# A change to a kernel

A Trainium2 kernel in Tile. Each change is traced through the code before it is run; then its result is given, and at the end why.

## The inputs

From the reference program:

~~~python
D_MODEL = 1024
BATCH = 1
SEQ = 512
DEPTH = 2
GRID_W = 64
CTX_LEN = 256
HEAD_DIM = 64
NA_HEADS = 8
NA_WIDTH = NA_HEADS * HEAD_DIM
WIN_R = 8
WIN_C = 16
GQA_Q_HEADS = 8
GQA_KV_HEADS = 2
GQA_GROUP = GQA_Q_HEADS // GQA_KV_HEADS
GQA_WIDTH = GQA_Q_HEADS * HEAD_DIM
GQA_KV_WIDTH = GQA_KV_HEADS * HEAD_DIM
Q_BLOCK = 128
ROPE_THETA = 10000.0
ROT_AXIS = HEAD_DIM // 2
EPS = 1e-6
SPLIT_SIZES = (NA_WIDTH, NA_WIDTH, GQA_KV_WIDTH, GQA_KV_WIDTH,
               NA_WIDTH, GQA_WIDTH, NA_WIDTH, GQA_WIDTH, D_MODEL, D_MODEL)
KV_COLS = 2 * NA_WIDTH + 2 * GQA_KV_WIDTH
IN_COLS = sum(SPLIT_SIZES)
kernel_name = "hybrid_na_gqa_prefix_dit"
_drawn_inputs = setup_inputs
def setup_inputs(seed: int = 0) -> dict:
    key = jax.random.key(seed)
    ks = jax.random.split(key, 16)
    f32 = jnp.float32
    nrm = lambda k, shape, s: jax.random.normal(k, shape, f32) * s
    return {
        "x": nrm(ks[0], (BATCH, SEQ, D_MODEL), 1.0),
        "c": nrm(ks[1], (BATCH, D_MODEL), 1.0),
        "ctx": nrm(ks[2], (BATCH, CTX_LEN, D_MODEL), 1.0),
        "c_ctx": nrm(ks[3], (D_MODEL,), 1.0),
        "w_ada": nrm(ks[4], (DEPTH, D_MODEL, 3 * D_MODEL), D_MODEL ** -0.5),
        "b_ada": nrm(ks[5], (DEPTH, 3 * D_MODEL), 0.02),
        "norm_g": 1.0 + nrm(ks[6], (DEPTH, D_MODEL), 0.05),
        "w_in": nrm(ks[7], (DEPTH, D_MODEL, IN_COLS), D_MODEL ** -0.5),
        "q_norm_a": 1.0 + nrm(ks[8], (DEPTH, HEAD_DIM), 0.05),
        "k_norm_a": 1.0 + nrm(ks[9], (DEPTH, HEAD_DIM), 0.05),
        "q_norm_b": 1.0 + nrm(ks[10], (DEPTH, HEAD_DIM), 0.05),
        "k_norm_b": 1.0 + nrm(ks[11], (DEPTH, HEAD_DIM), 0.05),
        "rpb": nrm(ks[12], (DEPTH, NA_HEADS, 2 * WIN_R - 1, 2 * WIN_C - 1), 0.1),
        "w_o_a": nrm(ks[13], (DEPTH, NA_WIDTH, D_MODEL), NA_WIDTH ** -0.5),
        "w_o_b": nrm(ks[14], (DEPTH, GQA_WIDTH, D_MODEL), GQA_WIDTH ** -0.5),
        "w_out": nrm(ks[15], (DEPTH, D_MODEL, D_MODEL), D_MODEL ** -0.5),
    }
def setup_inputs(seed=0):
    import zlib
    import numpy as np
    out = dict(_drawn_inputs(seed))
    spreads = {}
    factors = {'b_ada': 3.645,
     'norm_g': 3.98,
     'q_norm_a': 8.0,
     'k_norm_a': 8.0,
     'q_norm_b': 8.0,
     'k_norm_b': 8.0,
     'rpb': 8.0}
    for name, (base, spread) in spreads.items():
        noise = np.random.default_rng([zlib.crc32(name.encode()), seed]).standard_normal(out[name].shape)
        drawn = base * np.exp(spread * noise) if base else spread * noise
        out[name] = __import__('jax').numpy.asarray(drawn.astype(out[name].dtype))
    for name, factor in factors.items():
        out[name] = (out[name] * factor).astype(out[name].dtype)
    return out
~~~

## The kernel

This version passes the check below. Parts that the changes do not touch are left out, as marked.

~~~python
from contextlib import ExitStack
import concourse.bass as bass
import concourse.tile as tile
from concourse import mybir
from concourse._compat import with_exitstack
F32 = mybir.dt.float32
F32R = mybir.dt.float32r
BF16 = mybir.dt.bfloat16
AF = mybir.ActivationFunctionType
ALU = mybir.AluOpType
AX = mybir.AxisListType.X
DM = 1024
NLAT = 512
NCTX = 256
NTOK = NLAT + NCTX
HD = 64
GRID_W = 64
ROWS = 8
# ... lines 19 to 30 stand in the diff
XB, RX = 6, 2
C_AK, C_AV, C_BKV, C_AQ, C_BQ, C_AZ, C_BZ, C_GA, C_GB = (
    0, 512, 1024, 1280, 1792, 2304, 2816, 3328, 4352)
def R(ap):
    return ap.bitcast(F32R)
def F(ap):
    return ap.bitcast(F32)
@with_exitstack
def hybrid_kernel(es: ExitStack, tc, x, ctx, cvec, w_ada, w_ada0, small, gvec, w_in, w_o_a, w_o_b, w_out,
                  bias_int, bias_edge, rope, ident_d, out):
    nc = tc.nc
    V, S, G, T = nc.vector, nc.scalar, nc.gpsimd, nc.tensor
    cp = es.enter_context(tc.tile_pool(name="cp", bufs=1))
    bigp = es.enter_context(tc.tile_pool(name="bigp", bufs=9))
    wp = es.enter_context(tc.tile_pool(name="wp", bufs=8))
    sp = es.enter_context(tc.tile_pool(name="sp", bufs=3))
    ztp = es.enter_context(tc.tile_pool(name="ztp", bufs=2))
    drp = es.enter_context(tc.tile_pool(name="drp", bufs=1, space=bass.MemoryType.DRAM))
    uid = [0]
    def nm(s):
        uid[0] += 1
        return f"{s}_{uid[0]}"
    def big(name):
        return bigp.tile([128, 3072], F32, tag="big", name=nm(name))
    pm = {}
    def ps_pool(stack, kind, bufs, cols):
        pool = tc.tile_pool(name=nm("ps" + kind), bufs=bufs, space=bass.MemoryType.PSUM, reuse_waits="tile")
        pm[kind] = (stack.enter_context(pool), cols)
    ps_pool(es, "f", 1, 512)
    ps_pool(es, "t", 2, 512)
    es.callback(lambda: pm["es"].close())
    def open_ps(x=0, **kinds):
        if "es" in pm:
            pm["es"].close()
        pm["es"] = ExitStack()
        pm["n"], pm["i"] = x + 1, 0
        if x:
            kinds["x"] = (x, 512)
        for kind, (bufs, cols) in kinds.items():
            ps_pool(pm["es"], kind, bufs, cols)
    def psw(n=512, kind="w"):
        if kind == "w":
            kind = "f" if pm["i"] % pm["n"] == 0 else "x"
            pm["i"] += 1
        pool, cols = pm[kind]
        return pool.tile([128, cols], F32, tag=kind, name=nm("ps" + kind))[:, :n]
# ... lines 77 to 88 left out
    open_ps(x=5)
# ... lines 90 to 101 left out
    def load_x(t):
        xt = npool.tile([128, DM], F32, tag="x", name=nm("x"), bufs=XB)
        nc.sync.dma_start(xt, x_src(t))
        xts0.append(xt)
# ... lines 106 to 108 left out
    G.memset(ehalf, -0.5)
    cth = stp.tile([16, 128], F32, name="cth")
    S.activation(cth, crow, AF.Tanh, scale=0.5)
    csl = stp.tile([16, 128], F32, name="csl")
    V.scalar_tensor_tensor(csl, cth, 1.0, crow, ALU.add, ALU.mult)
# ... lines 114 to 118 left out
    pt = psw(16, "t")
    T.transpose(pt, csl, ident[0:16, 0:16])
    V.tensor_copy(scol[:, :, 0:2], pt.rearrange("p (v k) -> p k v", v=2))
    gcol = cp.tile([128, 68], F32, name="gcol")
    pt = psw(68, "t")
    T.transpose(pt, stg, ident[0:68, 0:68])
    V.tensor_copy(gcol, pt)
    bsc = cp.tile([128, 2, 8], F32, name="bsc")
    V.tensor_scalar(bsc, gcol[:, 0:32].rearrange("p (l a k) -> p l a k", l=2, a=2)[:, :, 1, :], 1.0, None, ALU.add)
# ... lines 128 to 131 left out
        return wp.tile([128, 512], F32, tag="raw", name=nm("raw"), bufs=3)
    def mod_finish(l, sums, k0, k1):
# ... lines 134 to 136 left out
        V.tensor_tensor(sh, sums[:, 0].rearrange("p k v -> p v k"), row(gcol[:, 16 * l + k0:16 * l + k1]), ALU.add)
        V.tensor_tensor(sc, sums[:, 1].rearrange("p k v -> p v k"), row(bsc[:, l, k0:k1]), ALU.add)
        V.tensor_tensor(sc, sc, row(g32[:, l, k0:k1]), ALU.mult)
    def ada_load(q, pool):
        ws = []
        for h in range(2):
# ... lines 143 to 145 left out
            ws.append(w)
        return ws
    def ada_part(q, ws, pool):
        pt = psw(512, "t")
        for h, w in enumerate(ws):
            for j in range(4):
                T.matmul(pt[32 * j:32 * j + 32], scol[:, 4 * h + j, :], w[:, j, :], start=h == 0, stop=h == 1)
        row = pool.tile([128, 512], F32, tag="row", name=nm("row"), bufs=1)
        S.copy(row, pt)
        pt = psw(512, "t")
        for f in range(4):
            T.transpose(pt[:, 128 * f:128 * f + 128], row[:, 128 * f:128 * f + 128], ident)
        sums = pool.tile([128, 2, 2, 2], F32, tag="sums", name=nm("sums"))
        V.tensor_reduce(sums.rearrange("p a f v -> p (a f) v"),
                        pt.rearrange("p (f j v) -> p f v j", f=4, j=4)[:, :, 0:2, :], AX, ALU.add)
        mod_finish(0, sums, 2 * q, 2 * q + 2)
    def ada_steps(l, tiles, halves, nv, pool):
        cb = {}
        def load(h):
            cb[h] = pool.tile([128, 2, 512], F32, tag="cb", name=nm("cb"), bufs=1)
            for v in range(nv):
                src = cd[8 * v + 4 * h:8 * v + 4 * h + 4].rearrange("k p -> (k p)").unsqueeze(0)
                nc.sync.dma_start(cb[h][:, v, :], src.to_broadcast([128, 512]))
        def load_tile(h, i):
            cb["w"] = pool.tile([128, 512], F32, tag="rawb", name=nm("rawb"), bufs=2)
            nc.sync.dma_start(cb["w"], w_ada[l, h, i])
        def dot(h, i, v):
            if v == 0:
                load_tile(h, i)
            w = cb["w"]
            o = w if v == nv - 1 else pool.tile([128, 512], BF16, tag="junk", name=nm("junk"), bufs=1)
            behind(ON_DVE, lambda: V.tensor_tensor_reduce(o, w, cb[h][:, v, :], 1.0, 0.0, ALU.mult, ALU.add,
                                                          asum[:, i, h, v:v + 1]))
        res = []
        for h in halves:
            res += [lambda h=h: load(h)] + [lambda h=h, i=i, v=v: dot(h, i, v) for i in tiles for v in range(nv)]
        return res
# ... lines 183 to 201 left out
    def make_hx(l, t, xt, hx, pool):
# ... lines 203 to 210 left out
        for h in range(2):
# ... lines 212 to 214 left out
            for k in range(4):
                kk = 4 * h + k
                S.activation(full[:, kk, :], pt[:, 128 * k:128 * k + 128], AF.Identity,
                             bias=modc[:, l, v, kk:kk + 1], scale=modc[:, l, v, 8 + kk:9 + kk])
            hi = hx[0][h].rearrange("p (k n) -> p k n", k=4)[:, :, 128 * t:128 * t + 128]
            lo = hx[1][h].rearrange("p (k n) -> p k n", k=4)[:, :, 128 * t:128 * t + 128]
# ... lines 221 to 226 left out
        S.activation(junk, xt, AF.Square, accum_out=ss)
# ... lines 228 to 235 left out
    def start_mod(k, yT, hx, cuts):
        d = yT[k // 4].rearrange("p (k n) -> p k n", k=4)[:, k % 4, :]
        hi, lo = hx_k(hx, 0, k), hx_k(hx, 1, k)
# ... lines 239 to 245 left out
    def load_w(src, col0, n, nk, lo_eng, k0=0, own=None, bufs=8):
        pool, x = (wp, "") if own is None else (own, "x")
        res = []
        for k in range(k0, k0 + nk):
            raw = raw_tile()
            nc.sync.dma_start(raw[:, :n], src[128 * k:128 * k + 128, col0:col0 + n])
            hi = pool.tile([128, 512], F32R, tag="whi" + x, name=nm("whi"), bufs=bufs)
            S.copy(hi[:, :n], raw[:, :n])
            lo = pool.tile([128, 512], F32R, tag="wlo" + x, name=nm("wlo"), bufs=bufs)
# ... lines 255 to 258 left out
    def load_w2(src, col0, nk, lo_eng):
        res = []
        for i in range(nk // 2):
# ... lines 262 to 264 left out
            hi = wp.tile([128, 512], F32R, tag="whi", name=nm("whi"), bufs=8)
            S.copy(hi, raw)
            lo = wp.tile([128, 512], F32R, tag="wlo", name=nm("wlo"), bufs=8)
# ... lines 268 to 276 left out
        T.matmul(ps, lhs[0], rhs[0], start=first, stop=False)
        T.matmul(ps, lhs[0], rhs[1], start=False, stop=False)
        T.matmul(ps, lhs[1], rhs[0], start=False, stop=last)
    def tok_mm(ps, w, n, a, t, k0, k1):
        for k in range(k0, k1):
            hi, lo = a(0, k), a(1, k)
# ... lines 283 to 285 left out
        ps = psw(n)
# ... lines 287 to 289 left out
    def chan_proj(w, f, a, n0, n1, evac):
        ps = psw(n1 - n0)
        nk = len(w)
        for k in range(nk):
            hi, lo = a(0, k), a(1, k)
# ... lines 295 to 297 left out
    def start_mods(q):
        cuts = (0, 256, 512, 768) if q == 0 else (0, 768)
# ... lines 300 to 302 left out
    hp = {"late": [], "lag": 0}
    def behind(engine, fn):
        ins = nc.cur_bb.bb.instructions
        n = len(ins)
        last = next(i.name for i in ins[::-1] if i.engine == engine)
        fn()
        for i in nc.cur_bb.bb.instructions[n:]:
            if i.engine == engine:
                tc.add_manual_dep(i, last, mybir.DependencyInfo(
                    mybir.DependencyClass.NoSync, mybir.DependencyReason.DATA), reason="program order")
                last = i.name
# ... lines 314 to 316 left out
    def run(fill, n):
        for _ in range(min(n, len(fill))):
            fill.pop(0)()
# ... lines 320 to 331 left out
    def turn(y, npair, dst, t, perm, g):
# ... lines 333 to 343 left out
        else:
            c0 = 128 * t + (64 if perm and t < 4 else 0)
# ... lines 346 to 351 left out
    def evac_na(dst, perm, g, bufs=2, copy=None):
        def f(t, ps):
            y = hp["p"].tile([128, 512], F32, tag="y", name=nm("y"), bufs=bufs)
            if copy is not None:
                copy(t)(y, ps)
                ps = y
            rs = head_rstd(ps, 8)
            mul_heads(y, ps, rs, 8)
            to_channels(y, 4, dst, t, perm, g)
        return f
    def split_v(ps, hi, lo, hi_src=None):
        S.copy(R(hi), ps)
        V.tensor_tensor(R(lo), ps, hi, ALU.subtract)
    def evac_va(dsts):
        def f(t, ps):
            d = dsts[t // 3].rearrange("p (t n) -> p t n", t=3)[:, t % 3, :]
            d = d.rearrange("p (r q d) -> p r q d", q=4, d=64)
            s = ps.rearrange("p (r e d) -> p r e d", e=2, d=64)
            hi, lo = d[:, :, 0:4:3, :], d[:, :, 1:3, :]
            split_v(s, hi, lo)
        return f
    def rope_heads(npair, ps, rs, ta, tb, dst, t):
        nh, n = 2 * npair, 128 * npair
        y = hp["p"].tile([128, 512], F32, tag="ry", name=nm("ry"), bufs=2)
        mul_heads(y[:, :n], ps, rs, nh)
        r = hp["p"].tile([128, n], F32, tag=f"rr{npair}", name=nm("rr"), bufs=4 if npair == 1 else 3)
# ... lines 378 to 380 left out
        if tb is not None:
            G.tensor_tensor(yv, yv, tb.unsqueeze(1).to_broadcast([128, nh, 64]), ALU.mult)
            rg = r[:, :n].rearrange("p (g s j) -> p g s j", s=2, j=16)
            yg = y[:, :n].rearrange("p (g s j) -> p g s j", s=2, j=16)
            V.tensor_tensor(rg, rg, yg[:, :, ::-1, :], ALU.add)
        to_channels(r, npair, dst, t, False, None)
    def layer(l, hx, nxt, mid):
        first = l == 0
        ntok = NTOK if first else NLAT
        qt = 6 if first else 4
        a_hx = lambda part, k: hx_k(hx, part, k)
        spans = [(0, 512), (512, 768)] if first else [(0, 512)]
        W = w_in[l]
        nv = 2 if first else 1
        def gate_steps(halves, pool):
            return (ada_steps(l, range(16, 24), halves, nv, pool)
                    + ([lambda: ada_gate(l, nv)] if 1 in halves else []))
        gq = gcol[:, 48 + 2 * l:49 + 2 * l]
        gk = cp.tile([128, 1], F32, name=nm("gk"))
        V.tensor_scalar(gk, gcol[:, 49 + 2 * l:50 + 2 * l], 8.0, None, ALU.mult)
        att = {}
        def fill_chunks(col0, dst, spill, silu, eng):
            def evac(f, n0, n1, ps):
                if spill is None:
# ... lines 405 to 407 left out
                S.activation(d, ps, AF.Tanh, scale=0.5)
                if silu:
                    V.scalar_tensor_tensor(d, d, 1.0, ps, ALU.add, ALU.mult)
                if spill is not None:
                    nc.sync.dma_start(spill[:, f, n0:n1], d)
            res = []
            for i in range(2):
                st = {}
                def ld(i=i, st=st):
                    st["w"] = load_w2(W, col0 + 256 * i, KT, eng)
                res.append((ld, [lambda f=f, n0=n0, n1=n1, i=i, st=st:
                                 chan_proj(st["w"], f, a_hx, n0, n1, lambda f, a, b, ps: evac(2 * i + f, a, b, ps))
                                 for f in range(2) for n0, n1 in spans]))
            return res
        def in_order(chunks):
            res = [ld for ld, _ in chunks[:2]]
            for i, (_, pieces) in enumerate(chunks):
                res += pieces
                if i + 2 < len(chunks):
                    res.append(chunks[i + 2][0])
            return res
# ... lines 429 to 436 left out
        def hilo(src, dst, fs):
            sv = src.rearrange("p (f n) -> p f n", f=4)
            for f in fs:
                S.copy(R(dst[0][:, f, :ntok]), sv[:, f, :ntok])
                G.tensor_tensor(R(dst[1][:, f, :ntok]), sv[:, f, :ntok], dst[0][:, f, :ntok], ALU.subtract)
        def load_tg(c):
            nc.sync.dma_start(tg[c].rearrange("p (f n) -> p f n", f=4)[:, :, :ntok], gs[c][:, :, :ntok])
        def o_chunks(br, prepare, evac):
            src = (w_o_a if br == "a" else w_o_b)[l]
            act = lambda part, k: gated[br][part][:, k, :]
            res = []
            for i in range(4):
                st = {}
                def ld(i=i, st=st):
                    st["w"] = load_w2(src, 256 * i, 4, mix_lo)
                pieces = [lambda f=f, n0=n0, n1=n1, i=i, st=st:
                          chan_proj(st["w"], f, act, n0, n1, lambda f, a, b, ps: evac(2 * i + f, a, b, ps))
                          for f in range(2) for n0, n1 in spans]
                res.append((ld, ([prepare] if i == 0 and prepare else []) + pieces))
            return res
        def prepare():
            gated["a"] = hilo_tiles("ga")
            hilo(za, gated["a"], range(4))
# ... lines 460 to 464 left out
        def evac_a(f, n0, n1, ps):
            a = tg_part(0, f, n0, n1)
            V.scalar_tensor_tensor(a, a, 1.0, ps, ALU.add, ALU.mult)
        bgp_es = ExitStack()
        kav = big("ka").rearrange("p (j n) -> p j n", j=4)
        if first:
            w, pss = [], [psw() for t in range(6)]
            for q in range(4):
                if q == 0:
                    mid(0, lambda: w.extend(load_w(W, C_AK, 512, 2, mix_lo)))
                if q < 3:
                    mid(q + 1, lambda: w.extend(load_w(W, C_AK, 512, 2, mix_lo, 2 * q + 2)))
                start_mods(q)
                for t in range(6):
                    tok_mm(pss[t], w, 512, a_hx, t, 2 * q, 2 * q + 2)
            es_n.close()
            st_es.close()
            hp["p"] = bgp_es.enter_context(tc.tile_pool(name=f"cp{l}", bufs=1, reuse_waits="tile"))
            ev = evac_na(kav, False, gk, 5, lambda t: V.tensor_copy if t % 2 else S.copy)
# ... lines 484 to 490 stand in the diff
            hp["lag"] = 2
            for t in range(6):
# ... lines 493 to 499 stand in the diff
            tok_proj(w, 512, a_hx, t, evac_va(va))
            if first:
# ... lines 502 to 508 stand in the diff
        za = big("za")
        fill = fill_chunks(C_AZ, lambda: za, None, True, mix_lo) + fill_chunks(C_BZ, None, zs, True, mix_lo)
        gates = []
        for c in range(4):
            gates += g_chunks(c)
        fill = in_order(fill + gates[:n_na])
        run(fill, 2)
        for t in range(qt):
            tok_proj(w, 512, a_hx, t, evac_na(qav, True, gq, 5 if first else 4))
            run(bg, per_bg)
        run(bg, len(bg))
        for i in range(PRE_NA * len(spans)):
            run(fill, 1)
# ... lines 522 to 524 left out
        if True:
            def softmax_tail(p, n, r, pieces, eng=None):
                V.reciprocal(r, r)
                for i, (c0, c1) in enumerate(pieces):
                    if eng is None:
                        V.tensor_scalar(p[:, c0:c1], p[:, c0:c1], r[:, i:i + 1], 0.5, ALU.mult, ALU.mult)
                    else:
                        G.tensor_scalar(r[:, i:i + 1], r[:, i:i + 1], 0.5, None, ALU.mult)
                        G.tensor_tensor(p[:, c0:c1], p[:, c0:c1],
                                        r[:, i:i + 1].to_broadcast([128, c1 - c0]), ALU.mult)
            def transpose_split(blocks, n0=0, n1=512):
                pt = psw(512, "t")
                for src, c0 in blocks:
                    if c0 is None:
                        T.transpose(pt.rearrange("p (s n) -> p s n", n=64)[:, 0:8:7, :], src, ident)
                    else:
                        T.transpose(pt[:, c0:c0 + 128], src, ident)
                hi = att["p"].tile([128, 512], F32R, tag="pth", name=nm("pth"), bufs=att["nt"])
                lo = att["p"].tile([128, 512], F32R, tag="ptl", name=nm("ptl"), bufs=att["nt"])
                S.copy(hi[:, n0:n1], pt[:, n0:n1])
                V.tensor_tensor(lo[:, n0:n1], pt[:, n0:n1], F(hi[:, n0:n1]), ALU.subtract)
                return hi, lo
            def head_out(po, e, dst):
                n = dst.shape[-1]
                m, o = 64 * e, 64 * (1 - e)
                t1 = att["p"].tile([128, 512], F32, tag="ho", name=nm("ho"), bufs=1)
                S.copy(t1[m:m + 64, :n], po[o:o + 64, :n])
                V.tensor_tensor(t1[m:m + 64, :n], po[m:m + 64, :n], t1[m:m + 64, :n], ALU.add)
                G.tensor_tensor(dst, dst, t1[m:m + 64, :n], ALU.mult)
            def rows(a, half):
                return a[64 * half:64 * half + 64]
            def stage_k(src, e, kh, kl):
                k = rows(src, e)
                V.tensor_copy(rows(kh, e), k)
                S.copy(rows(kh, 1 - e), k)
# ... lines 560 to 587 stand in the diff
                p = p_tile()
                r = sp.tile([128, 2], F32, tag="r", name=nm("r"), bufs=8)
                for i in range(2):
                    S.activation(p[:, 256 * i:256 * i + 256], pss[:, 256 * i:256 * i + 256], AF.Exp,
                                 bias=mx[:, i:i + 1], accum_out=r[:, i:i + 1])
                softmax_tail(p, 512, r, [(0, 256), (256, 512)])
                return p
            def ctx_values(p, vsl, dst, e):
                hi, lo = transpose_split(
                    [(p[:, 256 * i + 128 * k:256 * i + 128 * k + 128], 256 * k + 128 * i)
                     for k in range(2) for i in range(2)])
                po = psw(256, "v")
                for k in range(2):
                    T.matmul(po, vsl(4 + k), hi[:, 256 * k:256 * k + 256], start=k == 0, stop=False)
                    T.matmul(po, vsl(4 + k), lo[:, 256 * k:256 * k + 256], start=False, stop=k == 1)
# ... lines 603 to 662 stand in the diff
                def vsl(t):
                    d = va[t // 3].rearrange("p (t n) -> p t n", t=3)[:, t % 3, :]
                    return R(d[:, 128 * h:128 * h + 128])
                po = psw(512, "v")
                for k in range(2):
                    c0 = 256 + 128 * k
                    hi, lo = transpose_split(
                        [(pe[:, c0:c0 + 128], None)]
                        + [(pp[:, c0:c0 + 128], 64 + 128 * i) for i, pp in enumerate((p0, p1, p2))])
                    T.matmul(po, vsl(4 + k), hi, start=k == 0, stop=False)
                    T.matmul(po, vsl(4 + k), lo, start=False, stop=False)
                hi, lo = transpose_split([(pe[:, 0:128], None), (p0[:, 0:128], 64), (p0[:, 128:256], 192),
                                          (p1[:, 0:128], 320)], 0, 448)
                for a in (hi, lo):
                    T.matmul(po[:, 0:192], vsl(0), a[:, 0:192], start=False, stop=False)
                    T.matmul(po[:, 64:320], vsl(1), a[:, 192:448], start=False, stop=False)
                hi, lo = transpose_split([(pe[:, 128:256], None), (p1[:, 128:256], 64), (p2[:, 0:128], 192),
                                          (p2[:, 128:256], 320)], 64, 512)
                for a in (hi, lo):
                    T.matmul(po[:, 192:448], vsl(2), a[:, 64:320], start=False, stop=False)
                    T.matmul(po[:, 320:512], vsl(3), a[:, 320:512], start=False, stop=a is lo)
# ... lines 684 to 724 stand in the diff
            hp["p"] = bp_es.enter_context(tc.tile_pool(name=f"bp{l}", bufs=2, reuse_waits="tile"))
            tabs = hp["p"].tile([128, 2, 2, 4, 64], F32, name=nm("tabs"), bufs=1)
            cosn = hp["p"].tile([128, 512], F32, tag="cosn", name=nm("cosn"), bufs=1)
            cosn = cosn.rearrange("p (a t n) -> p a t n", a=2, t=4)
            nc.sync.dma_start(cosn, rope)
            gbc = hp["p"].tile([128, 2, 64], F32, name=nm("gbc"), bufs=1)
            nc.sync.dma_start(gbc, gvec[:, 128 * l:128 * l + 128].to_broadcast([128, 128]))
            V.tensor_scalar(gbc[:, 1, :], gbc[:, 1, :], 8.0, None, ALU.mult)
            def make_tabs(i):
                for j in range(2):
# ... lines 735 to 738 left out
            kbv = hp["p"].tile([128, 1, 768], F32, name=nm("kb"), bufs=1)
            gk = R(big("gk")).rearrange("p (a n) -> p a n", a=4)
            gkt = [(gk[:, 2 * e], gk[:, 2 * e + 1]) for e in range(2)]
            def evac_bkv(t, ps):
# ... lines 743 to 749 left out
                S.copy(R(d[:, :, 0, :]), s)
                S.copy(R(d[:, :, 2, :]), s)
                V.tensor_tensor(R(d[:, :, 1, :]), s, d[:, :, 0, :], ALU.subtract)
            bg = []
            w = load_w2(W, C_BKV, KT, mix_lo)
            w_q = load_w(W, C_BQ, 512, 4, bq_lo) + load_w(W, C_BQ, 512, 4, bq_lo, 4, hp["p"], 4)
            hp["lag"] = 3
            for t in range(6):
                tok_proj(w, 256, a_hx, t, evac_bkv)
                if t == 2:
                    behind(ON_DVE, lambda: make_tabs(0))
                run(bg, 1)
            hp["lag"] = 2
            qbv = big("qb").rearrange("p (j n) -> p j n", j=4)
            fill = in_order(gates[n_na:] + o_chunks("a", prepare, evac_a))
            run(fill, 2)
            def evac_bq(t, ps):
                rs = head_rstd(ps, 8)
                if t < 4:
                    rope_heads(4, ps, rs, tabs[:, 0, 0, t], tabs[:, 0, 1, t], qbv, t)
                else:
                    rope_heads(4, ps, rs, gbc[:, 0, :], None, qbv, t)
            for t in range(qt):
                tok_proj(w_q, 512, a_hx, t, evac_bq)
                run(bg, 2)
                if t in STAGE_T:
                    e = STAGE_T.index(t)
                    stage_k(kbv[:, 0, :], e, gkt[e][0], gkt[e][1])
            zb = big("zb")
            for i in range(PRE_GQ * len(spans)):
# ... lines 780 to 803 stand in the diff
                    return R(vb[:, t, kv, 64 * e:64 * e + 128])
                po = psw(512, "v")
                for k in range(6):
                    hi, lo = transpose_split([(pp[:, 128 * k:128 * k + 128], 128 * i)
                                              for i, pp in enumerate(ps_)])
                    T.matmul(po, vsl(k), hi, start=k == 0, stop=False)
                    T.matmul(po, vsl(k), lo, start=False, stop=k == 5)
# ... lines 811 to 821 stand in the diff
                    load_tg(c)
# ... lines 823 to 829 stand in the diff
            extra = lambda name: mp.tile([128, 3072], F32, tag="extra", name=nm(name))
            gv = mp.tile([128, nv, DM], F32, tag="gate", name=nm("gate"), bufs=1)
            for v in range(nv):
                src = gd[l][8 * v:8 * v + 8].rearrange("k p -> (k p)").unsqueeze(0)
                nc.sync.dma_start(gv[:, v, :], src.to_broadcast([128, DM]))
            hilo(zb, gated["b"], [3])
            mg = []
            def evac_b(f, n0, n1, ps):
                a, b = tg_part(0, f, n0, n1), tg_part(1, f, n0, n1)
                V.scalar_tensor_tensor(b, b, 1.0, ps, ALU.add, ALU.mult)
                V.tensor_tensor(a, a, b, ALU.add)
                hi, lo = [m[:, f % 4, n0:n1] for m in mg[f // 4]]
                S.copy(R(hi), a)
                V.tensor_tensor(R(lo), a, hi, ALU.subtract)
            chunks = o_chunks("b", None, evac_b)
            chunks[0][0]()
            for i in range(4):
                if i < 3:
                    chunks[i + 1][0]()
                if i % 2 == 0:
                    mg.append(hilo_tiles("m"))
                for piece in chunks[i][1]:
                    piece()
            nt = 6 if first else 4
            xv = [a.rearrange("p (t n) -> p t n", t=3) for a in (big("xt0"), extra("xt1"))]
            xts = []
            for t in range(nt):
                xt = xv[t // 3][:, t % 3, :]
                nc.sync.dma_start(xt, x_src(t) if first else xs1[128 * t:128 * t + 128, :])
                xts.append(xt)
            a_m = lambda part, k: mg[k // 4][part][:, k % 4, :]
            bg = ada_steps(1, range(16), (1,), 2, mp) + [lambda: ada_mod(1)] if first else []
            run(bg, 1)
            per_bg = -(-len(bg) // nt)
            for n in range(2):
                w = load_w(w_out[l], 512 * n, 512, KT, mix_lo)
                def evac_o(t, ps, n=n):
# ... lines 867 to 870 left out
                    V.tensor_tensor(xt[:, cs], xt[:, cs], t1, ALU.add)
                    if not first:
                        nc.sync.dma_start(o_lat[16 * t:16 * t + 16][:, :, cs], xt[:, cs])
                    elif n == 1:
                        if t < 4:
                            nc.sync.dma_start(xs1[128 * t:128 * t + 128, :], xt)
                        late.append(lambda: make_hx(1, t, xt, nxt(), mp))
                late = []
                for t in range(nt):
                    tok_proj(w, 512, a_m, t, evac_o)
                    run(bg, per_bg)
                    run(late, len(late) - 1)
                run(late, len(late))
    ada_w = {}
    def start_part(q, load):
# ... lines 886 to 897 left out
        ada_part(q, ada_w.pop(q), npool)
# ... lines 899 to 908 left out
_INS = ['x', 'ctx', 'cvec', 'w_ada', 'w_ada0', 'small', 'gvec', 'w_in', 'w_o_a', 'w_o_b', 'w_out',
        'bias_int', 'bias_edge', 'rope', 'ident']
_OUTS = [((1, 512, 1024), 'float32')]
def _layout(inputs):
    import numpy as np
    d = {k: np.asarray(v) for k, v in inputs.items()}
    rpb = d.pop('rpb')
    d['cvec'] = np.concatenate([d['c'].reshape(8, 128), d['c_ctx'].reshape(8, 128)])
# ... lines 917 to 920 left out
    norms = [np.concatenate([d[n][l], d[n][l]])[None] for l in range(2) for n in ('q_norm_a', 'k_norm_a')]
    d['small'] = np.concatenate([d['b_ada'][:, :2048].reshape(32, 128), d['norm_g'].reshape(16, 128)] + norms
                                + [d['b_ada'][:, 2048:].reshape(16, 128)])
    d['gvec'] = np.concatenate([d[n][l] for l in range(2) for n in ('q_norm_b', 'k_norm_b')])[None]
    qc, qr = np.arange(128) // 8, np.arange(128) % 8
    kc, kr = np.arange(256) // 8, np.arange(256) % 8
# ... lines 927 to 929 left out
    d['bias_int'] = np.where(inside, rpb[:, :, ro, np.where(inside, du, 0) + 7], np.float32(NEG))
    co = kc[None, :128] - qc[:, None] + 15
    co[64:] = kc[None, :128] - (qc[64:, None] - 8) + 7
    d['bias_edge'] = rpb[:, :, ro[:, :128], co]
    half = 16
    inv = (1.0 / (np.float32(10000.0) ** (np.arange(half, dtype=np.float32) / np.float32(half)))).astype(np.float32)
    tok = np.arange(NLAT)
    row, col = (tok % 8).astype(np.float32), (tok // 8).astype(np.float32)
    cs, sn = [], []
    for pos in (row, col):
        ang = pos[:, None] * inv[None, :]
        cc, ss = np.cos(ang).astype(np.float32), np.sin(ang).astype(np.float32)
        cs += [cc, cc]
        sn += [ss, -ss]
    tab = np.stack([np.concatenate(cs, 1), np.concatenate(sn, 1)])
    d['rope'] = np.ascontiguousarray(tab.reshape(2, 4, 128, 64).transpose(2, 0, 1, 3))
    d['ident'] = np.eye(128, dtype=np.float32)
    return d
def kernel(**inputs):
# ... lines 949 to 956 left out
    for name in _INS:
        a = _np.ascontiguousarray(inputs[name])
        arrays[f"in_{name}_dram"] = a
        args.append(nc.dram_tensor(f"in_{name}_dram", a.shape, _mybir.dt.from_np(a.dtype), kind="ExternalInput").ap())
    for i, (shape, dtype) in enumerate(_OUTS):
        dt = _mybir.dt.from_np(_np.dtype(dtype))
        args.append(nc.dram_tensor(f"out_{i}_dram", shape, dt, kind="ExternalOutput").ap())
# ... lines 964 to 968 left out
~~~

## The check

Each version is built for the chip and then run in the instruction-level simulator with its race detector on. The run must end, and the outputs must be finite and agree with the reference within bounds. A version can fail by a data race, a semaphore race, a deadlock, NaN or inf, wrong values, a read of memory that it has not written, or a refusal by the build. The simulator fills memory that was never written with NaN and refuses most reads of bytes that still belong to an earlier tile. Tile gives a tile its slot at its first write; tiles of one tag take their slots in the order in which the code first writes them, while other ready work may be reordered; a deadlock over slots is found when the kernel is built. The race detector takes semaphore waits and drains, with what follows from them, as order. Queue order serves between TensorE's matmuls and transposes, except in the row-tile case below; on another engine it does not order a compute instruction's write after an earlier compute instruction's read, whatever the distance. It also counts as data races, when nothing orders them, two engines on one PSUM bank and 32-partition quadrant, reads included; two matmuls from different row tiles of one tiling mode into one bank and quadrant; and two Pool instructions in which different Q7 cores both read or both write the same 16 partitions, the cores being counted from each operand's start partition. A wait on an engine's compute instruction covers its earlier compute instructions. Most reads of SBUF or PSUM bytes last written under another tensor's name are refused, padding included.

## Change 1, to the kernel above

~~~diff
--- before.py
+++ after.py
@@ -19,12 +19,13 @@
 KT = DM // 128
 EPS = 1e-6
 NEG = -1.0e30
-NP_NA = (9, 12)
+NP_NA = (8, 9)
 STAGE_T = (1, 2)
-NP_GQ = (10, 11)
+NP_GQ = (8, 11)
 NT_NA, NT_GQ = 2, 2
 NA_POOL = (1, 3)
 GQ_POOL = (1, 3)
+NS_GQ = 2
 GATES = (3, 3)
 PRE_NA, PRE_GQ = 1, 2
 ON_PE, ON_DVE = mybir.EngineType.PE, mybir.EngineType.DVE
@@ -484,7 +485,7 @@
             for t in range(5):
                 ev(t, pss[t])
             hp["lag"] = 4
-            bg = ada_steps(1, range(16), (0,), 2, hp["p"])
+            bg = ada_steps(1, range(16), (0,), 2, hp["p"]) + gate_steps((0,), hp["p"])
         else:
             hp["p"] = bgp_es.enter_context(tc.tile_pool(name=f"cp{l}", bufs=1, reuse_waits="tile"))
             w = load_w(W, C_AK, 512, KT, mix_lo)
@@ -493,7 +494,7 @@
                 tok_proj(w, 512, a_hx, t, evac_na(kav, False, gk, 4))
             bg = gate_steps((0, 1), hp["p"])
             run(bg, 1)
-        per_bg = -(-len(bg) // (2 + qt))
+        per_bg = -(-len(bg) // (5 + qt if first else 2 + qt))
         va = [big("va0"), big("va1")]
         w = load_w(W, C_AV, 512, KT, mix_lo)
         for t in range(6):
@@ -502,7 +503,7 @@
                 if t == 0:
                     ev(5, pss[5])
                 hp["lag"] = max(2, hp["lag"] - (t > 0))
-            if t > 2:
+            if t > (0 if first else 2):
                 run(bg, per_bg)
         qav = big("qa").rearrange("p (j n) -> p j n", j=4)
         w = load_w(W, C_AQ, 512, KT, mix_lo, own=hp["p"])
@@ -560,28 +561,34 @@
                 G.tensor_tensor(rows(kl, e), k, F(rows(kh, e)), ALU.subtract)
                 S.copy(rows(kl, 1 - e), F(rows(kl, e)))
             def stage_pair(src, n, tag, eng):
-                hi = att["p"].tile([128, n], F32R, tag=tag + "h", name=nm(tag + "h"), bufs=1)
-                lo = att["p"].tile([128, n], F32R, tag=tag + "l", name=nm(tag + "l"), bufs=1)
+                hi = att["p"].tile([128, n], F32R, tag=tag + "h", name=nm(tag + "h"), bufs=att["ns"])
+                lo = att["p"].tile([128, n], F32R, tag=tag + "l", name=nm(tag + "l"), bufs=att["ns"])
                 S.copy(hi, src[:, :n])
                 eng.tensor_tensor(lo, src[:, :n], F(hi), ALU.subtract)
                 return hi, lo
-            def pair_scores(ps, q, i, k, cuts):
+            def products(ps, q, k, e, i, cuts):
+                res = []
                 for c0, n, sl in cuts:
                     for m, (a, b) in enumerate(((0, 0), (0, 1), (1, 0))):
-                        for e in range(2):
-                            o = ps[e][:, c0:c0 + n]
-                            r = sl(rows(k[b], e))
-                            if len(r.shape) > 2:
-                                o = o.rearrange("p (s n) -> p s n", s=r.shape[1])
-                            T.matmul(o, rows(q[a], e)[:, 128 * i:128 * i + 128], r, start=m == 0, stop=m == 2)
+                        o, r = ps[:, c0:c0 + n], sl(rows(k[b], e))
+                        if len(r.shape) > 2:
+                            o = o.rearrange("p (s n) -> p s n", s=r.shape[1])
+                        res.append((n, lambda o=o, r=r, a=a, m=m: T.matmul(
+                            o, rows(q[a], e)[:, 128 * i:128 * i + 128], r, start=m == 0, stop=m == 2)))
+                return res
+            def abreast(lists):
+                put, had = (lambda fn: fn()), [0] * len(lists)
+                while any(lists):
+                    i = min((i for i in range(len(lists)) if lists[i]), key=lambda i: had[i])
+                    n, fn = lists[i].pop(0)
+                    had[i] += n
+                    put(fn)
+                    put = lambda fn: behind(ON_PE, fn)
             def cut(a, b):
                 return lambda k: k[:, a:b]
-            def ctx_scores(q, k):
-                pss = [ps_score() for e in range(2)]
-                for i in range(2):
-                    pair_scores([a[:, 256 * i:256 * i + 256] for a in pss], q, 4 + i, k,
-                                [(0, 256, cut(512, 768))])
-                return [ctx_probs(a) for a in pss]
+            def ctx_products(ps, q, k, e):
+                return [p for i in range(2) for p in products(ps[:, 256 * i:256 * i + 256], q, k, e, 4 + i,
+                                                              [(0, 256, cut(512, 768))])]
             def ctx_probs(pss):
                 mx = sp.tile([128, 2], F32, tag="mx", name=nm("mx"), bufs=8)
                 V.tensor_reduce(mx, pss.rearrange("p (i n) -> p i n", i=2), AX, ALU.max, negate=True)
@@ -603,60 +610,52 @@
                 head_out(po, e, dst)
             def p_tile():
                 return att["p"].tile([128, att["w"]], F32, tag="p", name=nm("p"), bufs=att["np"])
-            def ps_score(n=512):
-                return psw(n, "s")
-            def open_att(name, width, n_p, n_t):
+            def open_att(name, width, n_p, n_t, n_s):
                 st = ExitStack()
                 att["p"] = st.enter_context(tc.tile_pool(name=name, bufs=2, reuse_waits="tile"))
-                att["w"], att["np"], att["nt"] = width, n_p, n_t
+                att["w"], att["np"], att["nt"], att["ns"] = width, n_p, n_t, n_s
                 return st
-            open_ps(s=(4, 512), v=(1, 512))
-            na_es = open_att(f"na{l}", 512, NP_NA[l], NT_NA)
-            bint = att["p"].tile([128, 3, 256], F32, tag="bint", name=nm("bint"), bufs=1)
-            bedg = att["p"].tile([128, 3, 256], F32, tag="bedg", name=nm("bedg"), bufs=1)
-            V.memset(bint[:, 1], 0.0)
-            V.memset(bedg[:, 1], 0.0)
-            for e in (0, 2):
-                V.memset(bedg[0:64, e, 128:256], NEG)
-                V.memset(bedg[64:128, e, 0:128], NEG)
+            open_ps(x=1, s=(1, 1024), v=(2, 512))
+            na_es = open_att(f"na{l}", 512, NP_NA[l], NT_NA, 2)
+            bias = att["p"].tile([128, 5, 256], F32, tag="bias", name=nm("bias"), bufs=1)
+            V.memset(bias[:, 2], 0.0)
+            for b in (1, 4):
+                V.memset(bias[0:64, b, 128:256], NEG)
+                V.memset(bias[64:128, b, 0:128], NEG)
             def load_bias(h):
-                e = 2 * (h % 2)
-                nc.sync.dma_start(bint[:, e], bias_int[l, h])
+                b = 3 * (h % 2)
+                nc.sync.dma_start(bias[:, b], bias_int[l, h])
                 for i in range(2):
-                    nc.sync.dma_start(bedg[64 * i:64 * i + 64, e, 128 * i:128 * i + 128],
-                                        bias_edge[l, h, 64 * i:64 * i + 64])
+                    nc.sync.dma_start(bias[64 * i:64 * i + 64, b + 1, 128 * i:128 * i + 128],
+                                      bias_edge[l, h, 64 * i:64 * i + 64])
             def key_first(a, e):
                 a = a.rearrange("p (s n) -> p s n", s=2)
                 return a[:, ::-1, :] if e else a
-            def na_scores(j, q, k):
-                for e in range(2):
-                    load_bias(2 * j + e)
-                ps_ = [[], []]
-                for i in range(4):
-                    pss = [ps_score() for e in range(2)]
-                    if i == 0:
-                        pair_scores(pss, q, i, k, [(0, 128, cut(0, 128)), (128, 384, cut(384, 768))])
-                    else:
-                        o = 128 * (i - 1)
-                        step = 512 - o
-                        def sl(k, o=o, step=step):
-                            a = k[:, o:o + 256]
-                            return bass.AP(tensor=a.tensor, offset=a.offset,
-                                           ap=[a.ap[0], [step, 2], [1, 256]])
-                        pair_scores(pss, q, i, k, [(0, 512, sl)])
-                    for e in range(2):
-                        p = p_tile()
-                        mx = sp.tile([128, 2], F32, tag="mx", name=nm("mx"), bufs=8)
-                        V.tensor_tensor_reduce(key_first(p[:, :512], e), key_first(pss[e], e),
-                                               (bedg if i == 0 else bint)[:, e:e + 2], -1.0, 3e38,
-                                               ALU.add, ALU.min, mx[:, 0:1])
-                        r = sp.tile([128, 2], F32, tag="r", name=nm("r"), bufs=8)
-                        S.activation(p[:, :512], p[:, :512], AF.Exp, bias=mx[:, 0:1], scale=-1.0,
-                                     accum_out=r[:, 0:1])
-                        softmax_tail(p, 512, r[:, 0:1], [(0, 512)], G if i in NA_POOL else None)
-                        ps_[e].append(p)
-                        run(att["bg"], 1)
-                return ps_
+            def na_stage(j):
+                return (stage_pair(qav[:, j, :], 768 if first else 512, "q", V),
+                        stage_pair(kav[:, j, :], 768, "k", G))
+            def na_products(h, i, q, k, ps):
+                e = h % 2
+                if i == 0:
+                    load_bias(h)
+                    return products(ps, q, k, e, i, [(0, 128, cut(0, 128)), (128, 384, cut(384, 768))])
+                o = 128 * (i - 1)
+                def sl(k):
+                    a = k[:, o:o + 256]
+                    return bass.AP(tensor=a.tensor, offset=a.offset, ap=[a.ap[0], [512 - o, 2], [1, 256]])
+                return products(ps, q, k, e, i, [(0, 512, sl)])
+            def na_probs(h, i, ps):
+                e = h % 2
+                p = p_tile()
+                mx = sp.tile([128, 2], F32, tag="mx", name=nm("mx"), bufs=8)
+                V.tensor_tensor_reduce(key_first(p[:, :512], e), key_first(ps, e),
+                                       bias[:, 2:4 + (i == 0):1 + (i == 0)] if e else bias[:, i == 0:3:2 - (i == 0)], -1.0, 3e38,
+                                       ALU.add, ALU.min, mx[:, 0:1])
+                r = sp.tile([128, 2], F32, tag="r", name=nm("r"), bufs=8)
+                S.activation(p[:, :512], p[:, :512], AF.Exp, bias=mx[:, 0:1], scale=-1.0,
+                             accum_out=r[:, 0:1])
+                softmax_tail(p, 512, r[:, 0:1], [(0, 512)], G if i in NA_POOL else None)
+                return p
             def na_values(h, ps_):
                 pe, p0, p1, p2 = ps_
                 e = h % 2
@@ -684,41 +683,49 @@
                 zv = za.rearrange("p (f n) -> p f n", f=4)
                 head_out(po, e, zv[64 * e:64 * e + 64, h // 2, 0:512])
                 return vsl
-            def pipeline(fill, spread, scores_of, values_of, last=None, bg=[]):
-                n = len(fill)
-                prev = None
-                def step(h):
-                    run(fill, len(fill) - (n - n * min(h + 1, spread) // spread))
-                for j in range(4):
-                    att["bg"] = bg if j > 1 or pm["n"] == 1 else []
-                    st = scores_of(j)
-                    for e in range(2):
-                        if prev is not None:
-                            values_of(2 * j - 2 + e, prev)
-                        step(2 * j + e)
-                    prev = st
-                values_of(6, prev)
+            def attend(fill, spread, n, stage, products_of, probs_of, values_of, last=None, bg=[]):
+                per, lag, nf = (5 if first else 4), 2, len(fill)
+                staged, probs, ready = {}, {h: [] for h in range(8)}, []
+                def values():
+                    h = ready.pop(0)
+                    values_of(h, probs.pop(h))
+                for s in range(4 * per + lag):
+                    att["bg"] = bg if s > 2 * per or pm["n"] == 1 else []
+                    todo = [divmod(s - lag * e, per) + (e,) for e in range(2) if 0 <= s - lag * e < 4 * per]
+                    w = 512 if n <= 512 else 1024
+                    bank = psw(2 * w, "s")
+                    lists = []
+                    for j, i, e in todo:
+                        if i == e == 0:
+                            staged[j] = stage(j)
+                        ps = bank[:, w * e:w * e + (n if i < 4 else 512)]
+                        lists.append(ctx_products(ps, *staged[j], e) if i == 4 else
+                                     products_of(2 * j + e, i, *staged[j], ps))
+                    abreast(lists)
+                    for j, i, e in todo:
+                        h = 2 * j + e
+                        ps = bank[:, w * e:w * e + (n if i < 4 else 512)]
+                        probs[h].append(ctx_probs(ps) if i == 4 else probs_of(h, i, ps))
+                        run(att["bg"], 1)
+                        if i == per - 1:
+                            ready.append(h)
+                            if len(ready) == 2:
+                                values()
+                            run(fill, len(fill) - (nf - nf * min(h + 1, spread) // spread))
                 if last is not None:
                     run(fill, len(fill))
                     last()
                 run(bg, len(bg))
-                values_of(7, prev)
+                values()
                 run(fill, len(fill))
-            def na_first(j):
-                k = stage_pair(kav[:, j, :], 768, "k", G)
-                q = stage_pair(qav[:, j, :], 768 if first else 512, "q", V)
-                ps_ = na_scores(j, q, k)
-                return ps_, ctx_scores(q, k) if first else None
             def values_of(dst, f):
-                def g(h, st):
-                    e = h % 2
-                    vsl = f(h, st[0][e])
+                def g(h, ps_):
+                    vsl, e = f(h, ps_[:4]), h % 2
                     if first:
                         zv = dst.rearrange("p (f n) -> p f n", f=4)
-                        ctx_values(st[1][e], vsl, zv[64 * e:64 * e + 64, h // 2, 512:768], e)
+                        ctx_values(ps_[4], vsl, zv[64 * e:64 * e + 64, h // 2, 512:768], e)
                 return g
-            bg = gate_steps((0,), att["p"]) if first else []
-            pipeline(fill, 9, na_first, values_of(za, na_values), bg=bg)
+            attend(fill, 9, 512, na_stage, na_products, na_probs, values_of(za, na_values))
             na_es.close()
             open_ps(x=5)
             bp_es = ExitStack()
@@ -780,24 +787,21 @@
                 run(fill, 1)
                 turn_late(1 if i == 0 else 0)
             bp_es.close()
-            gq_es = open_att(f"gq{l}", 768, NP_GQ[l], NT_GQ)
-            open_ps(s=(2, 1024), v=(1, 512))
+            gq_es = open_att(f"gq{l}", 768, NP_GQ[l], NT_GQ, NS_GQ)
+            open_ps(s=(1, 2048), v=(1, 512))
             nc.sync.dma_start(zb.rearrange("p (f n) -> p f n", f=4)[:, :, :ntok], zs[:, :, :ntok])
-            def gq_scores(q, k):
-                ps_ = [[], []]
-                for i in range(4):
-                    pss = [ps_score(768) for e in range(2)]
-                    pair_scores(pss, q, i, k, [(0, 512, cut(0, 512)), (512, 256, cut(512, 768))])
-                    for e in range(2):
-                        p = p_tile()
-                        mx = sp.tile([128, 2], F32, tag="mx", name=nm("mx"), bufs=8)
-                        V.tensor_reduce(mx[:, 0:1], pss[e], AX, ALU.max, negate=True)
-                        r = sp.tile([128, 2], F32, tag="r", name=nm("r"), bufs=8)
-                        S.activation(p, pss[e], AF.Exp, bias=mx[:, 0:1], accum_out=r[:, 0:1])
-                        softmax_tail(p, 768, r[:, 0:1], [(0, 768)], G if i in GQ_POOL else None)
-                        ps_[e].append(p)
-                        run(att["bg"], 1)
-                return ps_
+            def gq_stage(j):
+                return stage_pair(qbv[:, j, :], 768 if first else 512, "q", V), gkt[j // 2]
+            def gq_products(h, i, q, k, ps):
+                return products(ps, q, k, h % 2, i, [(0, 512, cut(0, 512)), (512, 256, cut(512, 768))])
+            def gq_probs(h, i, ps):
+                p = p_tile()
+                mx = sp.tile([128, 2], F32, tag="mx", name=nm("mx"), bufs=8)
+                V.tensor_reduce(mx[:, 0:1], ps, AX, ALU.max, negate=True)
+                r = sp.tile([128, 2], F32, tag="r", name=nm("r"), bufs=8)
+                S.activation(p, ps, AF.Exp, bias=mx[:, 0:1], accum_out=r[:, 0:1])
+                softmax_tail(p, 768, r[:, 0:1], [(0, 768)], G if i in GQ_POOL else None)
+                return p
             def gq_values(h, ps_):
                 e, kv = h % 2, h // 4
                 def vsl(t):
@@ -811,11 +815,6 @@
                 zv = zb.rearrange("p (f n) -> p f n", f=4)
                 head_out(po, e, zv[64 * e:64 * e + 64, h // 2, 0:512])
                 return vsl
-            def gq_first(j):
-                k = gkt[j // 2]
-                q = stage_pair(qbv[:, j, :], 768 if first else 512, "q", V)
-                ps_ = gq_scores(q, k)
-                return ps_, ctx_scores(q, k) if first else None
             def early():
                 for c in (1, 3):
                     tg[c] = big("tg")
@@ -823,7 +822,7 @@
                 gated["b"] = hilo_tiles("gb")
                 hilo(zb, gated["b"], range(3))
             bg = gate_steps((1,), att["p"]) if first else []
-            pipeline(fill, 8, gq_first, values_of(zb, gq_values), early, bg)
+            attend(fill, 8, 768, gq_stage, gq_products, gq_probs, values_of(zb, gq_values), early, bg)
             gq_es.close()
         with tc.tile_pool(name=f"mrg{l}", bufs=1, reuse_waits="tile") as mp:
             open_ps(x=5)
~~~

### Trace

1. The hunks in order.
- Constants: `NP_NA = (8, 9)` and `NP_GQ = (8, 11)` are the slot counts of tag "p"; `NS_GQ = 2` is new.
- Layer 0: `gate_steps((0,), hp["p"])` joins `bg` (tags cb, rawb, junk; `asum`).
- `per_bg` and `t > (0 if first else 2)`: `bg` starts earlier in layer 0.
- `stage_pair`: `bufs=att["ns"]`, 2 in both phases.
- `products`, `abreast`, `ctx_products`: score matmuls of the two heads are interleaved and chained by `behind(ON_PE, fn)`.
- NA set-up: `open_ps(x=1, s=(1, 1024), v=(2, 512))`; one `bias` tile [128, 5, 256] replaces `bint` and `bedg`.
- `na_stage`, `na_products`, `na_probs`: one "p" tile per call, new bias slices.
- `attend` replaces `pipeline`: `per` is 5 or 4, `lag = 2`, one "s" tile per step, `values()` when `len(ready) == 2`.
- GQA: `open_ps(s=(1, 2048), v=(1, 512))`, `gq_*` functions, `attend(fill, 8, 768, ...)`.

2. PSUM space. f takes 1 bank and t takes 2. NA adds x 1, s 2 (1024 fp32) and v 2, a total of 8. GQA adds s 4 and v 1, also 8. The Trainium skill, "PSUM — Partial Sum Buffer", gives 8 banks of 512 fp32 per partition, so both fit exactly.

3. Do two row tiles meet in one bank? `rows(q[a], e)` starts at partition 64·e, so e picks the row tile. NA: `w = 512`, e=0 writes columns 0:512 and e=1 writes 512:1024, different banks. GQA: `w = 1024`, e=0 writes 0:512 and 512:768, e=1 writes 1024:1536 and 1536:1792; each matmul stays inside one bank. With `bufs=1` the tile returns to the same slot, so within one phase each bank always has the same e. Cuts sharing a bank (0:128, 128:512) are separate lists of three matmuls kept in order inside one list, `start` then accumulate, so no group is left open when the next `start=True` hits that bank.

4. Bias slices. e=0, i=0: `bias[:, True:3:1]` is slots 1, 2 (edge, zero). e=0, i>0: `0:3:2` is slots 0, 2. e=1, i=0: `2:5:2` is slots 2, 4, and `key_first` reverses the halves so ctx columns meet slot 2 and keys meet slot 4. e=1, i>0: `2:4:1` is slots 2, 3. Writers: `load_bias` fills slot b and the diagonal blocks of b+1 with b = 0 or 3; memsets fill slot 2 and the off-diagonal blocks of 1 and 4. All five slots are written. `load_bias(h+2)` is traced at i=0 of the next pair, after head h's i=3 read, so the rewrite follows the reads.

5. Staged tiles. `stage(j)` is called at s = j·per for e=0; e=1 uses pair j until s = j·per + per + 1. `stage(j+2)` comes at (j+2)·per, later for per = 4 or 5. Two slots of qh, ql, kh, kl are enough.

6. Live "p" tiles, layer 0 NA, per = 5, 8 slots. `ctx_probs` also calls `p_tile()`, so each head makes 5. A head's tiles are last read in `values_of`.
- s=0, 1: head 0 i=0, 1; count 2.
- s=2: head 0 i=2, head 1 i=0; count 4.
- s=3: head 0 i=3, head 1 i=1; count 6.
- s=4: head 0 i=4 (count 7), `ready = [0]`, length 1, no `values()`; head 1 i=2, count 8.
- s=5: `todo` is (1,0,0), (0,3,1): head 2 i=0 is tile 9, head 1 i=3 is tile 10.
- s=6: head 2 i=1 is tile 11, head 1 i=4 is tile 12; `ready = [0, 1]`, and only here is `values()` traced for head 0.
So 12 tiles are written in code before the first release, against 8 slots. The passing code had 9 slots for more tiles than that (10 per pair), so the count alone decides nothing: `values` can be scheduled early if its inputs are ready. The question is whether head 0's release waits on a blocked tile.

7. What head 0's values need: its five p tiles (tiles 1, 2, 3, 5, 7, all within the first 8), tags t, pth, ptl, v, ho, `va` and `za`. The first t, pth and v tiles in code order after the scores belong to head 0, apart from any in `fill` pieces. `run(fill, ...)` at h=0 runs `nf*1//9` pieces through `psw` kind "w" (f or x banks) and `wp`, with no p tile. `behind` only ties a score matmul to the one before it in `abreast`; `values()` uses no `behind`. So head 0's values can run while tile 9 waits. Its first four tiles are released after `na_values`, the fifth after `ctx_values`.

8. Does PSUM "s" block it? The s=5 bank is read by probs for tiles 9 and 10, which wait for slots; s=6 matmuls wait for that bank. Head 0's values need neither. After them 5 slots are free: tiles 9 to 13 go ahead, including tile 12, which completes head 1.

9. Steady state: it is enough that the window from a head's first tile to its last fits, with older heads released. Head 1 spans tiles 4 to 12; live without head 0: 4, 6, 8, 9, 10, 11, 12, that is 7. Head 2: first tile 9, then 11, 13 (s=7), 15 (s=8), 17 (s=9); head 3 holds 14 and 16 meanwhile: 7 live once head 1 is gone. Head 3 needs tile 22 (s=11): own 14, 16, 18, 20, 22, head 4's 19, 21: 7. The last head has only its own 5. All at most 8; values run in head order, matching t, pth, v order. GQA layer 0 has the same count with 8 slots. Layer 1, per = 4: at most 4 + 2 = 6 against 9 and 11.

10. `behind(ON_DVE, ...)` in `dot`, GQA layer 0: `att["bg"] = bg` since `pm["n"] == 1`. `run(att["bg"], 1)` follows a probs call and ties the dot behind the last DVE instruction, which belongs to that p tile. A dot then waits on a p slot, but values read no `asum`, and the cb, rawb, junk tags are used only by `bg`. No cycle. In PSUM and `wp`, `fill` pieces traced before `values()` wait on f-bank and weight slots only.

11. Moved gate steps. `cb` has `bufs=1`; the gate's `load(0)` takes it after the 32 dots of tiles 0..15, all traced earlier. List length 33 + 17 = 50, `per_bg = ceil(50/11) = 5`, and `run(bg, len(bg))` drains the rest before the pool closes. `asum[:, 16:24, 0]` is written before `ada_gate` in GQA. The allocation of `asum` is left out.

12. SBUF, NA layer 0: p falls 2 KiB, bias falls 1 KiB (6 to 5), staging grows 12 KiB (4 tags × 3 KiB), and cb, rawb, junk (4 + 4 + 1 KiB) leave: net 0. Layer 1: p falls 6, bias 1, staging grows 3+3+2+2 = 10: +3 KiB over a pool of 12×2 + 6 + 10. GQA layer 0: p falls 6, staging +6. GQA layer 1: +4 KiB. The full total cannot be formed from the printed lines.

13. Tail: at s = 4·per + 1 head 7 is appended, `ready = [6, 7]`, head 6 runs; the final `values()` runs head 7. `early` calls `hilo(zb, ..., range(3))` after heads 0 to 6, so columns f 0..2 are complete.

14. No certain fault was found. The riskiest new thing is tag "p" with 8 slots while 12 tiles are traced before the first `values()`; it closes because `values_of(h, probs.pop(h))` depends only on head h's own tiles and the live window peaks at 8, then 7. Second is SBUF growth of 3 to 4 KiB in layer 1, not summable. The forecast is a pass.

Verdict before the run: it passes the check (chance of passing: 62 in 100).

### Result

The version passed the check. It also gave the right result on a Trainium2 chip.

## Why change 1 passed

A near version deadlocked:

~~~text
DeadlockException: Deadlock detected!
Tile qh_962_4490 (needed by I-4492, InstTensorCopy from kernel.py::566) is waiting for a slot of tag 'qh' of pool 'gq0' (bufs=1); all of that tag's slots are held by qh_902_4214.
Tile cb_1096_5107 (needed by I-5108, InstDMACopy from kernel.py::169) is waiting for a slot of tag 'cb' of pool 'gq0' (bufs=1); all of that tag's slots are held by cb_907_4231.
Tile rawb_979_4557 (needed by I-4558, InstDMACopy from kernel.py::172) is waiting for a slot of tag 'rawb' of pool 'gq0' (bufs=2); all of that tag's slots are held by rawb_959_4485, rawb_970_4522.
[cut]
~~~

From that version to this one (the hunks that bear on the fault; 5 others are left out):

~~~diff
--- before.py
+++ after.py
@@ -20,11 +20,11 @@
 EPS = 1e-6
 NEG = -1.0e30
-NP_NA = (7, 8)
+NP_NA = (8, 9)
 STAGE_T = (1, 2)
-NP_GQ = (10, 11)
+NP_GQ = (8, 11)
 NT_NA, NT_GQ = 2, 2
 NA_POOL = (1, 3)
 GQ_POOL = (1, 3)
-NS_GQ = 1
+NS_GQ = 2
 GATES = (3, 3)
 PRE_NA, PRE_GQ = 1, 2
@@ -824,5 +822,5 @@
                 gated["b"] = hilo_tiles("gb")
                 hilo(zb, gated["b"], range(3))
-            bg = gate_steps((0, 1), att["p"]) if first else []
+            bg = gate_steps((1,), att["p"]) if first else []
             attend(fill, 8, 768, gq_stage, gq_products, gq_probs, values_of(zb, gq_values), early, bg)
             gq_es.close()
~~~

The tightest place is the staged query pair under `lag = 2`. In `gq0` (`per` = 5), `stage(1)` writes a new `qh` at s=5, while head 1 still reads pair 0's `qh` at s=5 (i=3) and s=6 (i=4). `NS_GQ = 2`, through `bufs=att["ns"]`, lets both live: pair j is last read at s = j·per+per+1, before `stage(j+2)`.

With `NS_GQ = 1` the code gives a cycle. The new `qh` waits for the old one's release, which needs head 1's s=6 matmuls. They need the single "s" tile of `open_ps(s=(1, 2048), v=(1, 512))`, held until head 2's s=5 scores are read, and those need the new `qh`. `abreast` also chains head 1's s=5 matmuls behind head 2's first. The message names the tag: `qh_962_4490` waits on `qh_902_4214`, likely adjacent pairs. The `cb` and `rawb` lines are likely downstream: their readers are dots tied by `behind(ON_DVE, ...)` to stalled work, and `gate_steps((0, 1), att["p"])` put a second `cb` tile in that pool. The build found the cycle, so no program reached a chip.

The rule comes from the code and the message: a tag needs a slot for each tile that must be live at once. The earlier kernel ran with `bufs=1` because both heads finished a pair's scores before the next staging. `NS_GQ` changed alone: not run.

The trace in hindsight. Two figures are off, and neither bears on the result. Step 14 puts the peak of the "p" window at 8, but head 0 needs only tiles 1 to 7, so the window from a head's first tile to its last is at most 7 throughout layer 0. Step 12's layer 1 pool of 12×2 + 6 + 10 leaves out `pth`, `ptl` and `ho` (4 + 4 + 2 KiB). Step 5 decided it: it counted the overlap of pairs j and j+1 and closed on two slots, though it did not follow the one-slot cycle, and step 14 ranked tag "p" above it. The "p" windows of step 9 (7 and 6), the 50 pieces with `per_bg` = 5, the bank totals of 8 and the space changes (0, +3, 0, +4 KiB) recount correctly. Step 10's "f-bank and weight slots only" and step 7's "no p tile" rested on left-out lines (`hilo_tiles`, `g_chunks`, part of `evac`); step 11 rested on the unseen `asum`. The result settles the layer 1 space doubt of step 12 and that 8 "p" slots suffice.

To carry over. When a change skews two consumers of one staged tile by a lag, find the last step that reads tile j and the step that writes tile j+1. If they overlap and a shared one-slot PSUM tile or a forced TensorE order puts the last reads of tile j behind work that needs tile j+1, the staging tag needs two slots.
